# A change to a kernel

A Trainium2 kernel in Tile. Each change is traced through the code before it is run; then its result is given, and at the end why.

## The inputs

From the reference program:

~~~python
D_MODEL = 1024
BATCH = 1
SEQ = 512
DEPTH = 1
GRID_W = 64
CTX_LEN = 256
EPS = 1e-6
N_MOD = 6
SSD_HEADS = 16
SSD_HEAD_DIM = 64
SSD_INNER = SSD_HEADS * SSD_HEAD_DIM
SSD_GROUPS = 2
SSD_REP = SSD_HEADS // SSD_GROUPS
SSD_STATE = 128
SSD_CONV = 5
SSD_CHUNK = 128
SSD_XBC = SSD_INNER + 2 * SSD_GROUPS * SSD_STATE
CONV_DIM = 768
CONV_WIDTH = 31
POOL_DIM = 768
POOL_WINDOWS = (2, 4, 8, 16)
POOL_GROUPS = len(POOL_WINDOWS)
POOL_GROUP_DIM = POOL_DIM // POOL_GROUPS
POOL_OUT_DIM = D_MODEL // POOL_GROUPS
N_BRANCH = 3
FFN_HIDDEN = -(-(8 * D_MODEL) // (3 * 256)) * 256
IN_WIDTHS = (SSD_INNER, SSD_XBC, 2 * SSD_HEADS, 2 * CONV_DIM, POOL_DIM, N_BRANCH * D_MODEL)
IN_DIM = sum(IN_WIDTHS)
SPLIT_POINTS = tuple(int(v) for v in np.cumsum(IN_WIDTHS)[:-1])
kernel_name = 'hybrid_ssd_conformer_pool_dit_block'
_first_inputs = setup_inputs
~~~

The reference program's inputs, by name, type and shape:

~~~text
x: float32 [1, 512, 1024]
c: float32 [1, 1024]
ctx: float32 [1, 256, 1024]
c_ctx: float32 [1024]
w_ada: float32 [1, 1024, 6144]
b_ada: float32 [1, 6144]
norm1_g: float32 [1, 1024]
norm2_g: float32 [1, 1024]
w_in: float32 [1, 1024, 7968]
ssd_conv_w: float32 [1, 5, 1536]
ssd_conv_b: float32 [1, 1536]
ssd_a_log: float32 [1, 2, 16]
ssd_dt_bias: float32 [1, 2, 16]
ssd_d: float32 [1, 16]
ssd_norm_g: float32 [1, 1024]
ssd_w_out: float32 [1, 1024, 1024]
cv_dw_w: float32 [1, 31, 768]
cv_dw_b: float32 [1, 768]
cv_ln_g: float32 [1, 768]
cv_ln_b: float32 [1, 768]
cv_w_out: float32 [1, 768, 1024]
pool_w: float32 [1, 4, 192, 256]
pool_scale: float32 [1, 1024]
w_out: float32 [1, 1024, 1024]
ffn_w_gate: float32 [1, 1024, 2816]
ffn_w_up: float32 [1, 1024, 2816]
ffn_w_down: float32 [1, 2816, 1024]
final_g: float32 [1024]
~~~

## The kernel

This version passes the check below. Parts that the changes do not touch are left out, as marked.

~~~python
from collections import deque
from contextlib import ExitStack, contextmanager
import concourse.bass as bass
import concourse.tile as tile
from concourse import mybir
from concourse._compat import with_exitstack
F32 = mybir.dt.float32
F32R = mybir.dt.float32r
AF = mybir.ActivationFunctionType
ALU = mybir.AluOpType
P = 128
T = 512
TC = 256
KT = 8
EPS = 1e-6
NFF = 22
PLAIN_HEAD = 3
PLAIN_TAIL = 1
NW = 8
NM = 3
GATES_BEFORE_LN = 5
WOUT_HALVED = 3
CONV_STEPS_EARLY = (30, 18)
CONV_STEPS_XBC = (0, 0, 0, 1, 1, 1, 2, 2, 2, 2, 2, 2)
TAILS_KEPT_XBC = (1, 1, 1, 1, 1, 0, 0, 0, 0, 0, 0, 0)
I_CV, I_PL, I_XBC, I_Z, I_G1, I_G0 = 0, 12, 26, 38, 46, 54
VEC_FIELDS = [
# ... lines 28 to 30 left out
    ("final_g", 8),
    ("conv_b", 12),
    ("conv_w", 60),
    ("dw_b", 6),
    ("dw_w", 186),
    ("ln_g", 6),
    ("ln_b", 6),
    ("pool_s", 8),
    ("ssd_g", 8),
    ("rowmask", 4),
]
VEC_OFF = {}
_o = 0
for _n, _w in VEC_FIELDS:
    VEC_OFF[_n] = _o
    _o += _w
NVEC = _o
@with_exitstack
def hybrid_block(ctx, tc, x, cx, cck, cc, wad, wada, vec, prm, cst, inv, onehot, win, wdt, wcv, wpl, wso, wout, wgu, wdn, out):
    nc = tc.nc
    class Ordered:
        def __init__(self, engine):
            self.engine = engine
        def __getattr__(self, name):
            op = getattr(self.engine, name)
            return lambda *a, **k: tc.keep_in_program_order(op(*a, **k))
    V, S, PE = (Ordered(e) for e in (nc.vector, nc.scalar, nc.tensor))
    per = ctx.enter_context(tc.tile_pool(name="per", bufs=1))
    psum = ctx.enter_context(tc.tile_pool(name="psum", bufs=1, space=bass.MemoryType.PSUM))
    dram = ctx.enter_context(tc.tile_pool(name="dram", bufs=1, space=bass.MemoryType.DRAM))
    uid = [0]
    def nm(s):
        uid[0] += 1
        return f"{s}_{uid[0]}"
    def pt(pool, shape, tag, bufs, dt=F32):
        return pool.tile(shape, dt, tag=tag, name=nm(tag), bufs=bufs)
    def mmp():
        return pt(psum, [P, T], "mm", 3)
    def psp():
        return pt(psum, [P, T], "ps", 4)
    def tmp():
        return pt(per, [P, T], "tmp", 4)
    vec_t = per.tile([P, NVEC], F32, tag="vec", name="vec_t")
    def vc(field, i, n=1):
        o = VEC_OFF[field] + i
        return vec_t[:, o : o + n]
    ident = per.tile([P, P], F32, tag="ident", name="ident")
    inv_t = per.tile([P, 6, 8], F32, tag="inv", name="inv_t")
    prm_t = per.tile([P, 80], F32, tag="prm", name="prm_t")
    junk = per.tile([P, 1], F32, tag="junk", name="junk")
    mean = per.tile([P, P], F32, tag="mean", name="mean")
    V.memset(mean, 1.0 / 1024)
    eps_t = per.tile([P, 1], F32, tag="eps", name="eps_t")
    V.memset(eps_t, EPS)
    mod_l = per.tile([P, 48], F32, tag="modl", name="mod_l")
    mod_c = per.tile([P, 16], F32, tag="modc", name="mod_c")
    m1_l = per.tile([P, 8], F32, tag="m1l", name="m1_l")
    m1_c = per.tile([P, 8], F32, tag="m1c", name="m1_c")
    m2_l = per.tile([P, 8], F32, tag="m2l", name="m2_l")
    neg = per.tile([P, 22], F32, tag="neg", name="neg")
    lng_n, ssg_n, fin_n = neg[:, 0:6], neg[:, 6:14], neg[:, 14:22]
    def load_raw(src, n):
        raw = pt(per, [P, 1024], "wr", 3)
        nc.sync.dma_start(raw[:, :n], src)
        return raw
    def load_unit(src, n=1024, urgent=True):
        raw = load_raw(src, n)
        hi = pt(per, [P, 1024], "whi", 3, F32R)
        lo = pt(per, [P, 1024], "wlo", 3, F32R)
        with tc.high_priority():
            S.copy(hi[:, :n], raw[:, :n])
            if urgent:
                V.tensor_tensor(lo[:, :n], raw[:, :n], hi[:, :n], ALU.subtract)
        if not urgent:
            V.tensor_tensor(lo[:, :n], raw[:, :n], hi[:, :n], ALU.subtract)
        return hi, lo
    def split(dst_hi, dst_lo, src):
        S.copy(dst_hi, src)
        V.tensor_tensor(dst_lo, src, dst_hi, ALU.subtract)
    def mm3(o, w, col, rhs, first, last):
        hi, lo = w
        rh, rl = rhs
        PE.matmul(o, hi[:, col : col + P], rh, start=first, stop=False)
        PE.matmul(o, hi[:, col : col + P], rl, start=False, stop=False)
        PE.matmul(o, lo[:, col : col + P], rh, start=False, stop=last)
    def rnorm(ms, n, r, k=1.0, alloc=tmp):
        y0 = alloc()[:, :n]
        S.activation(y0, ms, AF.Abs_reciprocal_sqrt, bias=eps_t, scale=k)
        a = alloc()[:, :n]
        V.tensor_tensor(a, y0, y0, ALU.mult)
        V.scalar_tensor_tensor(a, ms, EPS / k, a, ALU.add, ALU.mult)
        V.scalar_tensor_tensor(r, a, 3.0 / k, y0, ALU.subtract, ALU.mult)
    def sq_acc(acc, src, first, n, q=None):
        if first:
            S.activation(acc[:, :n], src, AF.Square)
        else:
            q = (tmp() if q is None else q)[:, :n]
            S.activation(q, src, AF.Square)
            V.tensor_tensor(acc[:, :n], acc[:, :n], q, ALU.add)
    ph1 = ExitStack()
    f1 = ph1.enter_context(tc.tile_pool(name="f1", bufs=1))
    def slot_a(dt=F32):
        return pt(f1, [P, 2, T], "A", 3, dt)
    def slot_w(dt=F32, shape=None):
        return pt(f1, shape or [P, T], "W", NW, dt)
    def slot_m(dt=F32, shape=None):
        return pt(f1, shape or [P, T], "M", NM, dt)
    def slot_h(shape, dt=F32):
        return pt(f1, shape, "H", 2, dt)
    def slot_c(dt=F32):
        return pt(f1, [P, 1024], "C5", 4, dt)
    def slot_x(shape):
        return pt(per, shape, "X", 1)
    hh = []
    for t in range(KT):
        hh.append((pt(per, [P, T], "hh", 8, F32R), pt(per, [P, T], "hl", 8, F32R)))
    cck_t = per.tile([P, 48], F32, tag="cck", name="cck_t")
    cct = per.tile([P, KT, 32], F32, tag="cct", name="cct")
# ... lines 149 to 152 left out
    def norm_sum(tiles, n):
        acc = pt(per, [P, T], "sum", 1)
        for t, xt in enumerate(tiles):
            sq_acc(acc, xt, t == 0, n)
        ms = psp()[:, :n]
        PE.matmul(ms, mean, acc[:, :n], start=True, stop=True)
        r = acc[:, :n]
        rnorm(ms, n, r)
        return r
    def make_h(xt, r, m1, s1, hi, lo):
        V.scalar_tensor_tensor(xt, xt, m1, r, ALU.mult, ALU.mult)
        S.activation(xt, xt, AF.Identity, bias=s1)
        split(hi, lo, xt)
    xraw = slot_x([P, 2, KT, 256])
    raws = {}
    def ada_load(i):
        raws[i] = xraw[:, i // 2 % 2] if i % 2 == 0 else slot_h([P, KT, 256])
        nc.sync.dma_start(raws[i], wad[i])
    def first_load(u):
        pre.append((load_raw(win[u], 1024), mmp()))
    keep_warm = pt(psum, [P, 4, P], "y", 1)
    def warm(n):
        for i in range(n):
            PE.matmul(keep_warm[:, i % 4, :], mean, mean, start=True, stop=True)
    def ada_mm(i):
        raw = raws[i]
        o = psp()[:, 0:256]
        for k in range(KT):
            g = slice(32 * (k % 4), 32 * (k % 4) + 32)
            PE.matmul(o[g, :], cct[:, k, :], raw[:, k, :], start=k < 4, stop=k >= 4)
        sb = slot_m()[:, 0:256]
        S.copy(sb, o)
        return sb
    def ada_out(i, sb):
        tp = psp()
        for q in range(2):
            PE.matmul(tp[:, 2 * q : 2 * q + 2], sb[:, q * P : (q + 1) * P], sel[:, 0:2], start=True, stop=True)
        t3 = tp[:, 0:4].rearrange("p (q c) -> p q c", c=2)
        bi = 8 * (1 - i % 2) + i // 2 * 2
        V.tensor_tensor(mod_l[:, bi : bi + 2], t3[:, :, 0], vc("b_ada", bi, 2), ALU.add)
        nc.vector.tensor_tensor(mod_c[:, bi : bi + 2], t3[:, :, 1], vc("b_ada", bi, 2), ALU.add)
        if i % 2 == 0:
            hs = slice(i, i + 2)
            V.scalar_tensor_tensor(m1_l[:, hs], mod_l[:, bi : bi + 2], 1.0, vc("norm1_g", i, 2), ALU.add, ALU.mult)
            V.tensor_scalar(m1_l[:, hs], m1_l[:, hs], -0.5, None, ALU.mult)
    def first(us, ks):
        for u in us:
            for k in ks:
                mm3(pre[u][1], pre[u][0], k * P, hh[k], k == 0, k == KT - 1)
    def first_split(u):
        hi, lo = pt(per, [P, 1024], "whi", 3, F32R), pt(per, [P, 1024], "wlo", 3, F32R)
        split(hi, lo, pre[u][0])
        pre[u] = (hi, lo), pre[u][1]
    def h_scale(*ts):
        for t in ts:
            V.scalar_tensor_tensor(xs[t], xs[t], m1_l[:, t : t + 1], r, ALU.mult, ALU.mult)
    def h_shift(*ts):
        for t in ts:
            s1 = mod_l[:, t : t + 1]
            S.activation(hh[t][0], xs[t], AF.Identity, bias=s1)
        for t in ts:
            s1 = mod_l[:, t : t + 1]
            V.scalar_tensor_tensor(hh[t][1], xs[t], s1, hh[t][0], ALU.add, ALU.subtract)
    def h_full(*ts):
        for t in ts:
            S.activation(xs[t], xs[t], AF.Identity, bias=mod_l[:, t : t + 1])
    def dt_mm(ks, o, h):
        for k in ks:
            g = slice(32 * (k % 4), 32 * (k % 4) + 32)
            hk = h[k] if isinstance(h, list) else h[:, k, :]
            PE.matmul(o[g, :], wdt_t[:, 32 * k : 32 * k + 32], hk, start=k < 4, stop=k >= 4)
# ... lines 224 to 247 left out
    PE.matmul(ms, mean, acc, start=True, stop=True)
# ... lines 249 to 288 left out
    V, S, PE = nc.vector, nc.scalar, nc.tensor
# ... lines 290 to 298 left out
    def drain(gen):
        for _ in gen:
            pass
    @contextmanager
    def later(n):
        keep = tc.cur_priority
        tc.cur_priority = keep + n
        yield
        tc.cur_priority = keep
    def win_tile(i, bank=mmp):
        if pre:
            return pre.pop(0)
        w = load_unit(win[i])
        o = bank()
        for k in range(KT):
            mm3(o, w, k * P, hh[k], k == 0, k == KT - 1)
        return o
    mrg = dram.tile([P, KT, 2, T], F32, name="mrg")
    gat = dram.tile([P, KT, 2, T], F32, name="gat")
    zd = dram.tile([P, KT, T], F32, name="zd")
    yd = dram.tile([P, KT, T], F32, name="yd")
    ud = dram.tile([P, 6, T], F32, name="ud")
    ltd = dram.tile([2, P, T], F32, name="ltd")
    def spill_tile(i, dst, silu):
        o = win_tile(i)
        sp = tmp()
        if silu:
            S.activation(sp, o, AF.Silu)
        else:
            S.copy(sp, o)
        nc.sync.dma_start(dst, sp)
    acc_cv = [slot_a() for _ in range(3)]
    def acv(j):
        return acc_cv[j // 2][:, j % 2, :]
    def conv31(j):
        pads, accs = [], []
        for e in range(2):
            i = 2 * j + e
            flat = pt(f1, [P, 711], "U", 2)
            pad = flat.rearrange("p (r w) -> p r w", w=79)
            nc.gpsimd.memset(pad[:, :, 0:15], 0.0)
            nc.sync.dma_start(pad[:, 0:8, 15:79], ud[:, i, :].rearrange("p (r w) -> p r w", w=64))
            def tap(k, flat=flat):
                return flat[:, k : k + 632].rearrange("p (r w) -> p r w", w=79)[:, :, 0:64]
            acc = acv(i).rearrange("p (r w) -> p r w", w=64)
# ... lines 344 to 352 left out
    convs = deque()
    def conv_steps(n, ins=None):
        with ExitStack() as st:
            st.enter_context(later(100000))
            if ins is not None:
                st.enter_context(tc.issue_after(ins.ins))
            while n and convs:
                if next(convs[0], 0) == 0:
                    convs.popleft()
                else:
                    n -= 1
    def slot_u():
        return pt(f1, [P, 711], "U", 2)[:, 0:T]
# ... lines 366 to 371 left out
        PE.matmul(mu, mean, acc, start=True, stop=True)
# ... lines 373 to 376 left out
        PE.matmul(var, mean, acc, start=True, stop=True)
# ... lines 378 to 381 left out
    def glu_pair(j):
        for i in (2 * j, 2 * j + 1):
            ob = win_tile(I_CV + 2 * i)
            sg = tmp()
            S.activation(sg, ob, AF.Sigmoid)
            oa = win_tile(I_CV + 2 * i + 1)
            V.tensor_tensor(sg, oa, sg, ALU.mult)
            nc.sync.dma_start(ud[:, i, :], sg)
        convs.append(conv31(j))
    xc = slot_x([P, 4, 1024])
    def pool_tile(i, o, res):
# ... lines 393 to 401 left out
        d3 = dst.rearrange("p (r w) -> p r w", w=64)
        def shift_add(r0, r1, d):
            V.tensor_tensor(pad[:, r0:r1, :], pad[:, r0:r1, :], pad[:, r0 + d : r1 + d, :], ALU.add)
        def put(sl, src):
            n = sl.stop - sl.start
            V.tensor_tensor(d3[sl], src, inv_t[sl, i, :].unsqueeze(2).to_broadcast([n, 8, 64]), ALU.mult)
# ... lines 408 to 436 left out
        hi, lo = p[:, 0:T], p[:, T : 2 * T]
# ... lines 438 to 440 left out
    def ctx_norm():
        x3 = xc[:, 0:2, :].rearrange("p a (t n) -> p (a t) n", n=TC)
        nc.sync.dma_start(x3, cx)
        xs_c = [x3[:, t, :] for t in range(KT)]
        r = norm_sum(xs_c, TC)
        hq = [slot_h([P, 4, 2, TC], F32R) for _ in range(2)]
        for t in range(KT):
            h = hq[t // 4][:, t % 4]
            make_h(xs_c[t], r, m1_c[:, t : t + 1], mod_c[:, t : t + 1], h[:, 0, :], h[:, 1, :])
            hc.append((h[:, 0, :], h[:, 1, :]))
    def pool_all():
        plp, waiting = [], []
        def run_pooled():
            f, m, sg = waiting.pop(0)
            f(m, sg)
        for half in range(2):
            for i in range(3 * half, 3 * half + 3):
                pool_tile(i, win_tile(I_PL + 7 * half + i - 3 * half), plp)
                if waiting:
                    run_pooled()
            praw = load_raw(wpl[half], 1024)
            pw = []
            for e in range(2):
                hi, lo = slot_w(F32R), slot_w(F32R)
                split(hi, lo, praw[:, e * T : (e + 1) * T])
                pw.append((hi, lo))
            def pooled(m, sg, pw=pw):
                oy = psp()
                for q, kt in enumerate(((0, 1), (1, 2), (3, 4), (4, 5))[m // 2]):
                    col = q * 256 + (m % 2) * P
                    mm3(oy, pw[(m // 2) % 2], col, plp[kt], q == 0, q == 1)
                gp = tmp()
                V.scalar_tensor_tensor(gp, oy, vc("pool_s", m), sg, ALU.mult, ALU.mult)
                nc.sync.dma_start(mrg[:, m, 0, :], gp)
            for m in range(4 * half, 4 * half + 4):
                o = win_tile(I_PL + 7 * half + 3 + m - 4 * half)
                sg = tmp()
                S.activation(sg, o, AF.Sigmoid)
                waiting.append((pooled, m, sg))
                if len(waiting) > 1:
                    run_pooled()
        run_pooled()
# ... lines 483 to 491 left out
    conv_steps(CONV_STEPS_EARLY[1])
    oc = psp()[:, :TC]
    dt_mm(range(KT), oc, xc[:, 0:2, :].rearrange("p a (t n) -> p (a t) n", n=TC))
    dts = f1.tile([P, 6, 32], F32, tag="dts", name="dts")
    dte = f1.tile([P, 14, 32], F32, tag="dte", name="dte")
    wdec = f1.tile([P, 6, 32], F32, tag="wdec", name="wdec")
    tri = slot_w(shape=[P, 4, P])
    nc.sync.dma_start(tri, cst[:, 1:5, :])
    u_inc, l_inc, s_gt, s_lt = (tri[:, i, :] for i in range(4))
    misc = slot_w()
    dta = misc[:, 0:192].rearrange("p (d z h) -> p d z h", d=2, h=16)
    lnd = misc[:, 192:320].rearrange("p (d z h) -> p d z h", d=2, h=16)
    ea = misc[:, 320:352]
    ones = misc[:, 384:512]
    V.memset(ones, 1.0)
    lt = [f1.tile([P, T], F32R, tag=f"lt{d}", name=f"lt{d}") for d in range(2)]
    rt = f1.tile([P, T], F32R, tag="rt", name="rt")
    rs = f1.tile([P, T], F32, tag="rs", name="rs")
    msk = f1.tile([P, P], mybir.dt.int32, tag="msk", name="msk")
    nc.sync.dma_start(rs, onehot)
    V.tensor_copy(msk, s_gt)
    def dt_all():
        n = 192
        dtrc = slot_w()[:, :TC]
        S.copy(dtrc, oc)
        pst = psp()
        for z in range(6):
            src = dtr[:, z * P : (z + 1) * P] if z < 4 else dtrc[:, (z - 4) * P : (z - 3) * P]
            PE.matmul(pst[:, z * 32 : (z + 1) * 32], src, sel, start=True, stop=True)
        v = slot_w()[:, :n]
        V.tensor_tensor(
            v.rearrange("p (z c) -> p z c", c=32),
            pst[:, :n].rearrange("p (z c) -> p z c", c=32),
            prm_t[:, 0:32].unsqueeze(1).to_broadcast([P, 6, 32]),
            ALU.add,
        )
        e = slot_w()[:, :n]
        V.scalar_tensor_tensor(e, v, -1.0, v, ALU.mult, ALU.max)
        S.activation(e, e, AF.Exp, scale=-1.0)
# ... lines 531 to 534 left out
        V.tensor_tensor(e, e, q, ALU.mult)
        t2 = slot_w()[:, :n]
        V.tensor_tensor(t2, e, e, ALU.mult)
        V.tensor_scalar(q, t2, 1.0 / 19, None, ALU.mult)
        for c in (17, 15, 13, 11, 9, 7, 5, 3):
            V.scalar_tensor_tensor(q, q, 1.0 / c, t2, ALU.add, ALU.mult)
        V.scalar_tensor_tensor(q, q, 1.0, e, ALU.add, ALU.mult)
        V.tensor_scalar(v, v, 0.0, None, ALU.max)
        V.scalar_tensor_tensor(dts.rearrange("p z c -> p (z c)"), q, 2.0, v, ALU.mult, ALU.add)
        d4 = dts.rearrange("p z (d h) -> p d z h", d=2)
        ea4 = ea.rearrange("p (d h) -> p d h", d=2)
        for d in range(2):
            V.scalar_tensor_tensor(
                dta[:, d], d4[:, d], -1.0, ea4[:, d].unsqueeze(1).to_broadcast([P, 6, 16]), ALU.mult, ALU.mult
            )
            V.tensor_scalar(lnd[:, d], d4[:, d, 0:4], 1e-37, None, ALU.max)
        lflat = misc[:, 192:320]
        S.activation(lflat, lflat, AF.Ln)
        V.tensor_scalar(lflat, lflat, -1.0, None, ALU.mult)
        pc = psp()
        p3 = pc[:, :448].rearrange("p (z c) -> p z c", c=32)
        for d, (inc, st) in enumerate(((u_inc, s_gt), (l_inc, s_lt))):
            hs = slice(16 * d, 16 * d + 16)
            PE.matmul(p3[:, 0:4, hs], inc, dta[:, d, 0:4], start=True, stop=True)
            PE.matmul(p3[:, 4:10, hs], st, dta[:, d], start=True, stop=False)
            PE.matmul(p3[:, 8 + d, hs], ones, dta[:, d, 5 - d], start=False, stop=True)
        PE.matmul(
            p3[:, 10:14, :].rearrange("p z (d h) -> p z d h", d=2),
            ones,
            dta[:, :, 0:4].rearrange("p d z h -> p z d h"),
            start=True,
            stop=True,
        )
        S.activation(dte.rearrange("p z c -> p (z c)"), pc[:, :448], AF.Exp)
        V.tensor_tensor(wdec, dts, dte[:, 4:10, :], ALU.mult)
        for d, inc in enumerate((u_inc, l_inc)):
            pads = []
            for src in (dta, lnd):
                ap = slot_m(shape=[P, 4, P])
                nc.gpsimd.memset(ap, 0.0)
                ap5 = ap.rearrange("p z (u j) -> p (z u) j", j=32)
                s5 = src[:, d, 0:4, :].rearrange("p z (u j) -> p (z u) j", j=4)
                V.tensor_copy(ap5[:, :, 0:4], s5)
                V.tensor_copy(ap5[:, :, 4:8], s5)
                pads.append(ap)
            pl = psp()
            for flat in (True, False):
                for z in range(4):
                    zs = slice(z * P, (z + 1) * P)
                    if flat:
                        PE.matmul(pl[:, zs], pads[0][:, z, :], inc, start=z == 0, stop=z == 3)
                    else:
                        PE.matmul(pl[:, zs], pads[1][:, z, :], ident, start=False, stop=z == 3, skip_group_check=True)
                hi = slot_w(F32R)
                lo = slot_w(F32R)
                S.copy(hi, pl)
                V.tensor_tensor(lo, pl, hi, ALU.subtract)
                if flat:
                    hm = slot_w()
                    S.activation(hm, hi, AF.Identity, scale=vc("rowmask", 0))
                    V.scalar_tensor_tensor(hm, lo, vc("rowmask", 1), hm, ALU.mult, ALU.add)
                    nc.sync.dma_start(ltd[d], hm)
                else:
                    hm = slot_w()
                    S.activation(hm, hi, AF.Identity, bias=vc("rowmask", 2 + d), scale=vc("rowmask", 0))
                    V.scalar_tensor_tensor(lt[d], lo, vc("rowmask", 1), hm, ALU.mult, ALU.add)
    dt_all()
    glu_pair(2)
    pool_all()
    bt = f1.tile([P, 2, T], F32, tag="bt", name="bt")
    ct = f1.tile([P, 2, T], F32, tag="ct", name="ct")
    btok = f1.tile([P, 4, 2, P], F32, tag="btok", name="btok")
    btokc = slot_w(shape=[P, 2, 2, P])
    xtok = slot_x([P, 4, 1024])
    pinit = f1.tile([P, 2, 1024], F32, tag="pinit", name="pinit")
    mark = [V.tensor_copy(junk, eps_t)]
    def conv5(i, pad, n):
        a = slot_c()
        S.activation(a[:, 0:n], pad[:, 0:n], AF.Identity, bias=vc("conv_b", i), scale=vc("conv_w", i * 5))
        for k in range(1, 5):
            tap = V.scalar_tensor_tensor(
                a[:, 0:n], pad[:, k : n + k], vc("conv_w", i * 5 + k), a[:, 0:n], ALU.mult, ALU.add
            )
            mark.append(tap)
        return a
# ... lines 620 to 686 left out
    msq = f1.tile([P, 2, T], F32, tag="msq", name="msq")
    def ssd_gen(g):
        gs = slice(g * 512, (g + 1) * 512)
        prun = slot_h([P, 4, 512])
        def h3(ap):
            return ap.rearrange("p (h c) -> p h c", c=64)
        def bc(ap):
            return ap.unsqueeze(2).to_broadcast([P, 8, 64])
        def heads(d):
            return slice(16 * d + 8 * g, 16 * d + 8 * g + 8)
        def step(d, z, src, dst):
            xw = slot_w()
            V.tensor_tensor(h3(xw), h3(xtok[:, z, gs]), bc(wdec[:, z, heads(d)]), ALU.mult)
            sp = psp()
            PE.matmul(sp, btok[:, z, g, :], xw, start=True, stop=True)
            V.tensor_tensor(h3(dst), h3(src), bc(dte[:, 10 + z, heads(d)]), ALU.mult)
            V.tensor_tensor(dst, dst, sp, ALU.add)
        pb = {3: pinit[:, 1, gs]}
        for z in (3, 2, 1):
            pb[z - 1] = prun[:, z - 1, :]
            step(1, z, pb[z], pb[z - 1])
        yield
        pf = pinit[:, 0, gs]
        for z in range(4):
            zs = slice(z * P, (z + 1) * P)
            zc = slot_w(shape=[P, 4, P])
            nc.sync.dma_start(zc, zd[:, 4 * g : 4 * g + 4, zs])
            for d in range(2):
                for uu in (2 * g, 2 * g + 1):
                    r0 = 32 * uu + 8 + 2 * d
                    nc.sync.dma_start(
                        rs[r0 : r0 + 2, :].rearrange("i (j l) -> i j l", l=P),
                        ltd[d, 32 * uu : 32 * uu + 8, zs].rearrange("(i j) l -> i j l", i=2),
                    )
            hs = slice(64 * g, 64 * g + 64)
            S.copy(rt[hs, :], rs[hs, :])
            cb = psp()
            PE.matmul(cb[:, :P], bt[:, g, zs], ct[:, g, zs], start=True, stop=True)
            cbs = pt(f1, [P, P], "cbs", 1)
            S.copy(cbs, cb[:, :P])
            cbd = pt(f1, [P, 16], "cbd", 2)
            junk = pt(f1, [P, P], "cbj", 1)
            V.tensor_tensor_reduce(junk, cbs, ident, 1.0, 0.0, ALU.mult, ALU.add, cbd[:, 8:9])
            V.scalar_tensor_tensor(
                cbd[:, 0:8], dts[:, z, heads(1)], cbd[:, 8:9], prm_t[:, 64 + 8 * g : 72 + 8 * g], ALU.mult, ALU.add
            )
            xd = slot_w()
            nc.gpsimd.tensor_tensor(h3(xd), h3(xtok[:, z, gs]), bc(cbd[:, 0:8]), ALU.mult)
            v = slot_w()
            yo = psp()
            PE.matmul(yo, ct[:, g, zs], pf, start=True, stop=True)
            V.tensor_tensor(h3(v), h3(yo), bc(dte[:, z, heads(0)]), ALU.mult)
            v2 = slot_w()
            yo = psp()
            PE.matmul(yo, ct[:, g, zs], pb[z], start=True, stop=True)
            V.tensor_tensor(h3(v2), h3(yo), bc(dte[:, z, heads(1)]), ALU.mult)
            V.tensor_tensor(v, v, xd, ALU.add)
            V.tensor_tensor(v, v, v2, ALU.add)
            if z < 3:
                dst = prun[:, 3, :] if z % 2 == 0 else pinit[:, 0, gs]
                step(0, z, pf, dst)
                pf = dst
            y = pt(psum, [P, 4, P], "y", 1)
            for q in range(4):
                PE.matmul(
                    y[:, q, :], v[:, q * P : (q + 1) * P], ident, start=q == 0, stop=False, is_transpose=True
                )
            dps = [[], []]
            for d in range(2):
                for u in range(2):
                    rows = slice(64 * g + 32 * u, 64 * g + 32 * u + 32)
                    dps[u].append(psp())
                    PE.matmul(dps[u][d], lt[d][rows, zs], rt[rows, :], start=True, stop=True)
            for u in range(2):
                dp = dps[u]
                d3 = [q.rearrange("p (j l) -> p j l", l=P) for q in dp]
                V.copy_predicated(d3[0], msk.unsqueeze(1).to_broadcast([P, 4, P]), d3[1])
                wt = slot_m(shape=[P, 4, P])
                S.activation(wt.rearrange("p j l -> p (j l)"), dp[0], AF.Exp)
                V.tensor_tensor(wt, wt, cbs.unsqueeze(1).to_broadcast([P, 4, P]), ALU.mult)
                for j in range(4):
                    hg = 4 * u + j
                    ps = slice(64 * (hg % 2), 64 * (hg % 2) + 64)
                    PE.matmul(
                        y[ps, hg // 2, :],
                        xtok[:, z, g * 512 + hg * 64 : g * 512 + hg * 64 + 64],
                        wt[:, j, :],
                        start=False,
                        stop=hg > 5,
                    )
            V.tensor_tensor(zc, y, zc, ALU.mult)
            sq = slot_w(shape=[P, 4, P])
            S.activation(sq, zc, AF.Square)
            V.tensor_tensor(sq[:, 0:2, :], sq[:, 0:2, :], sq[:, 2:4, :], ALU.add)
            V.tensor_tensor(sq[:, 0, :], sq[:, 0, :], sq[:, 1, :], ALU.add)
            ms = psp()
            PE.matmul(ms[:, :P], mean, sq[:, 0, :], start=True, stop=True)
            S.copy(msq[:, g, zs], ms[:, :P])
            nc.sync.dma_start(yd[:, 4 * g : 4 * g + 4, zs], zc)
            yield
    silb = [None]
    def load_sil(t):
        nc.sync.dma_start(t, cc[0:1, :].to_broadcast([P, 1024]))
        tc.keep_in_program_order(S.activation(t, t, AF.Silu))
        silb[0] = t
# ... lines 792 to 794 left out
    def ada(n=1):
        for _ in range(n):
            if not adas:
                return
            chunk, t = adas.popleft()
            raw = load_raw(wada[(chunk - 2) * 8 + t], 1024)
            i = chunk * 8 + t
            V.tensor_tensor_reduce(
                raw, raw, silb[0], 1.0, vc("b_ada", i), ALU.mult, ALU.add, mod_l[:, i : i + 1]
            )
# ... lines 805 to 811 left out
    def gate_tiles(ms):
        for m in ms:
            spill_tile(I_G1 + m, gat[:, m, 1, :], False)
            ada(1)
            spill_tile(I_G0 + m, gat[:, m, 0, :], False)
            ada(1)
# ... lines 818 to 854 left out
        hi, lo = pt(per, [P, T], "hh", 8, F32R), pt(per, [P, T], "hl", 8, F32R)
# ... lines 856 to 882 left out
    def project(o, ws, rhs, sl):
        n = sum(kn for _, kn in ws)
        q = 0
        for w, kn in ws:
            for k in range(kn):
                mm3(o[:, sl], w, k * P, tuple(a[:, sl] for a in rhs[q]), q == 0, q == n - 1)
                q += 1
    def residual(m, o, gate, base, sl, q, ms=None):
        V.scalar_tensor_tensor(x1[:, m, sl], o[:, sl], gate, base[:, sl], ALU.mult, ALU.add)
        if ms is None:
            sq_acc(acc[:, sl], x1[:, m, sl], m == 0, sl.stop - sl.start, q)
        else:
            S.activation(q[:, sl], x1[:, m, sl], AF.Square)
            PE.matmul(ms, mean, q[:, sl], start=False, stop=True)
    def rms_head(sl):
        ms = psp()[:, : sl.stop - sl.start]
        PE.matmul(ms, mean, acc[:, sl], start=True, stop=False)
        return ms
    def rms_tail(ms, sl):
        rnorm(ms, sl.stop - sl.start, acc[:, sl])
    def wout_tile(m):
        if m % 2 == 0:
            xp.append(slot_a())
            nc.sync.dma_start(xp[-1], x[:, m : m + 2, :])
        return load_unit(wout[m]), mmp()
# ... lines 908 to 912 left out
    def prescale(m, sl):
        if m % 2 == 0 and sl.start == 0:
            up.append(slot_c())
        u = up[m // 2][:, (m % 2) * T : (m % 2 + 1) * T]
        S.activation(u[:, sl], x1[:, m, sl], AF.Copy, scale=m2_l[:, m : m + 1])
# ... lines 918 to 932 left out
    def h2_half(ms, sl):
        rms_tail(ms, sl)
        for t in range(KT):
            u = up[t // 2][:, (t % 2) * T : (t % 2 + 1) * T][:, sl]
            s1 = mod_l[:, 24 + t : 25 + t]
            V.tensor_tensor(u, u, acc[:, sl], ALU.mult)
            S.activation(h2[t][0][:, sl], u, AF.Identity, bias=s1)
            V.scalar_tensor_tensor(h2[t][1][:, sl], u, s1, h2[t][0][:, sl], ALU.add, ALU.subtract)
# ... lines 941 to 950 left out
    f2 = ctx.enter_context(tc.tile_pool(name="f2", bufs=1))
    def ffn_unit(u):
        w = load_unit(wgu[u // 2, :, (u % 2) * 1024 : (u % 2 + 1) * 1024], urgent=u > 2)
        return w, mmp() if u > 2 else psp()
# ... lines 955 to 960 left out
        for (_, lo), o in first:
# ... lines 962 to 964 left out
    def plain(u):
        if u < 3:
            return first[u][1]
        w, o = ffn_unit(u)
        project(o, [(w, KT)], h2, whole[0])
        return o
    def gated(up, sg):
        h = pt(f2, [P, T], "hid", NFF)
        V.tensor_tensor(h, up, sg, ALU.mult)
        hid.append(h)
    def plain_pair(i):
        sg = tmp()
        S.activation(sg, plain(2 * i), AF.Silu)
        gated(plain(2 * i + 1), sg)
    H = T // 2
    left, right = slice(0, H), slice(H, T)
    def half_tiles(k0, sl):
        return [tuple(a[:, sl] for a in h2[k0 + k]) for k in range(4)]
    def quad(tag, bufs, dt=F32):
        return pt(f2, [P, 4, H], tag, bufs, dt)
# ... lines 985 to 991 left out
        def put(dst, fn):
            for q in range(2):
                V.tensor_tensor(dst[:, 2 * q : 2 * q + 2, :], *fn(q), ALU.subtract)
            hi, lo = quad("T", 8, F32R), quad("T", 8, F32R)
            split(hi, lo, dst)
            made.append([(hi[:, k, :], lo[:, k, :]) for k in range(4)])
            return dst
# ... lines 999 to 1003 left out
    def fast_pair(i):
        g, u = (load_raw(wgu[i, :, e * 1024 : (e + 1) * 1024], 1024) for e in range(2))
        c = slice(0, T), slice(T, 2 * T)
        sa, sb = pt(f2, [P, 2 * T], "S", 2), pt(f2, [P, 2 * T], "S", 2)
        def parts(src, n, tag=None):
            if tag is None:
                hi, lo = pt(per, [P, 1024], "whi", 3, F32R), pt(per, [P, 1024], "wlo", 3, F32R)
            else:
                hi, lo = pt(f2, [P, 1024], "shi", 4, F32R), pt(f2, [P, 1024], "slo", 4, F32R)
            split(hi[:, :n], lo[:, :n], src)
            return hi, lo
# ... lines 1015 to 1020 left out
        wt = parts(sb, 1024, 1)
# ... lines 1022 to 1024 left out
        def product(o, w, base, rhs, first):
            for k in range(4):
                cs = slice(base + k * P, base + (k + 1) * P)
                for n, (x, y) in enumerate(((w[0], 0), (w[0], 1), (w[1], 0))):
                    PE.matmul(
                        o[:, left], x[:, cs], rhs[k][y],
                        start=first and k + n == 0, stop=k == 3 and n == 2, skip_group_check=True,
                    )
        def p1():
            product(b1, wa, 0, x11, True)
            with tc.high_priority():
                S.copy(gt[:, left], b1[:, left])
        def p7():
            product(b2, ws, 0, d3, True)
            with tc.high_priority():
                S.copy(ut[:, right], b2[:, left])
        def p6():
            product(b1, ws, T, d2, False)
            with tc.high_priority():
                S.copy(ut[:, left], b1[:, left])
        def p2():
            product(b3, wa, T, x21, True)
            with tc.high_priority():
                V.tensor_tensor(gt[:, left], gt[:, left], b3[:, left], ALU.add)
                S.activation(gt[:, left], gt[:, left], AF.Silu)
        def p5():
            product(b1, wt, 0, d1, False)
            with tc.high_priority():
                V.tensor_tensor(ut[:, right], ut[:, right], b1[:, left], ALU.add)
        def p4():
            product(b2, wu, 0, d4, False)
            with tc.high_priority():
                V.tensor_tensor(ut[:, left], ut[:, left], b2[:, left], ALU.add)
        def p3():
            product(b1, wt, T, x22, False)
            with tc.high_priority():
                S.activation(gt[:, right], b1[:, left], AF.Silu)
                gated(ut, gt)
# ... lines 1063 to 1065 left out
    d3, d1, d2, d4 = token_sums()
# ... lines 1067 to 1069 left out
    load_sil(f2.tile([P, 1024], F32, tag="sil", name="sil_f"))
# ... lines 1071 to 1083 left out
    hs = []
# ... lines 1085 to 1116 left out
def _layout(inputs):
    import numpy as np
    f = {k: np.asarray(v) for k, v in inputs.items()}
    def ch(v):
        v = np.asarray(v).reshape(-1, P)
        return v.T
    def act(a):
        return np.ascontiguousarray(a.T.reshape(-1, P, a.shape[0]).transpose(1, 0, 2))
    def tiles(w):
        k, n = w.shape
        t = w.reshape(k // P, P, n // P, P).transpose(2, 1, 0, 3)
        return np.ascontiguousarray(t.reshape(n // P, P, k))
    d = {}
    d["x"] = act(f["x"][0])
    d["cx"] = act(f["ctx"][0])
    cck = np.stack([f["c"][0], f["c_ctx"]], axis=1).reshape(KT, P, 2).transpose(1, 0, 2).reshape(P, 16)
    sel = (np.arange(P)[:, None] % 32 == np.arange(32)[None, :]).astype(np.float32)
    d["cck"] = np.ascontiguousarray(np.concatenate([cck, sel], axis=1))
    wa = f["w_ada"][0][:, :2048].reshape(KT, P, 2, 4, 256).transpose(3, 2, 1, 0, 4)[:, ::-1]
    d["wad"] = np.ascontiguousarray(wa).reshape(8, P, KT, 256)
    d["cc"] = np.ascontiguousarray(np.stack([f["c"][0], f["c_ctx"]]))
    d["wada"] = np.ascontiguousarray(f["w_ada"][0][:, 2048:].T.reshape(32, P, 1024))
    k = np.arange(P)
    rowmask = np.zeros((P, 4), np.float32)
    rowmask[:, 0] = (k % 32) < 4
    rowmask[:, 1] = ((k % 32) >= 4) & ((k % 32) < 8)
    rowmask[:, 2] = ((k % 32) >= 8) & ((k % 32) < 10)
    rowmask[:, 3] = ((k % 32) >= 10) & ((k % 32) < 12)
    cw = f["ssd_conv_w"][0].reshape(5, 12, P).transpose(2, 1, 0).reshape(P, 60)
    dw = f["cv_dw_w"][0].reshape(31, 6, P).transpose(2, 1, 0).reshape(P, 186)
    cols = [
        ch(f["b_ada"]), ch(f["norm1_g"]), ch(f["norm2_g"]), ch(f["final_g"]), ch(f["ssd_conv_b"]), cw,
        ch(f["cv_dw_b"]), dw, ch(f["cv_ln_g"]), ch(f["cv_ln_b"]), ch(f["pool_scale"]), ch(f["ssd_norm_g"]), rowmask,
    ]
    d["vec"] = np.ascontiguousarray(np.concatenate(cols, axis=1))
    row = np.concatenate([f["ssd_dt_bias"].reshape(-1), f["ssd_a_log"].reshape(-1), f["ssd_d"].reshape(-1)])
    d["prm"] = np.ascontiguousarray(np.broadcast_to(row, (P, 80)))
    kk, ll = k[:, None], k[None, :]
    d["cst"] = np.ascontiguousarray(
        np.stack([kk == ll, kk <= ll, kk >= ll, kk > ll, kk < ll], axis=1).astype(np.float32)
    )
    pos = np.arange(8)
    inv = np.zeros((P, 6, 8), np.float32)
    for i in range(6):
        for half in range(2):
            w = (2, 4, 8, 16)[(i * P + half * 64) // 192]
            lo = w // 2
            cnt = np.clip(pos - lo + w, 0, 8) - np.clip(pos - lo, 0, 8)
            inv[half * 64 : half * 64 + 64, i, :] = np.float32(1.0) / cnt.astype(np.float32)
    d["inv"] = inv
    oh = np.zeros((P, 4, P), np.float32)
    for u in range(4):
        for j in range(4):
            oh[32 * u + j, j, :] = -1.0
            oh[32 * u + 4 + j, j, :] = -1.0
    d["onehot"] = oh.reshape(P, 512)
    wt = f["w_in"][0]
    cv = 2592
    order = []
    for i in range(6):
        order += [cv + 768 + i * P, cv + i * P]
    for half in range(2):
        order += [4128 + i * P for i in range(3 * half, 3 * half + 3)]
        order += [4896 + 2048 + i * P for i in range(4 * half, 4 * half + 4)]
    order += [1024 + i * P for i in (8, 9, 10, 11, 0, 1, 2, 3, 4, 5, 6, 7)]
    order += [i * P for i in range(8)]
    order += [4896 + 1024 + i * P for i in range(8)]
    order += [4896 + i * P for i in range(8)]
    win = np.empty((len(order), P, 1024), np.float32)
    for i, o in enumerate(order):
        win[i] = wt[:, o : o + P].reshape(8, P, P).transpose(1, 0, 2).reshape(P, 1024)
    d["win"] = win
    d["wdt"] = np.ascontiguousarray(wt[:, 2560:2592].reshape(8, P, 32).transpose(1, 0, 2).reshape(P, 256))
    d["wcv"] = tiles(f["cv_w_out"][0])
    pw = f["pool_w"][0]
    wpl = np.zeros((2, P, 4, 256), np.float32)
    for g in range(4):
        full = np.zeros((2, P, 256), np.float32)
        if g % 2 == 0:
            full.reshape(256, 256)[:192] = pw[g]
        else:
            full.reshape(256, 256)[64:] = pw[g]
        for q in range(2):
            wpl[g // 2, :, (g % 2) * 2 + q, :] = full[q]
    d["wpl"] = wpl.reshape(2, P, 1024)
    d["wso"] = tiles(f["ssd_w_out"][0])
    d["wout"] = tiles(f["w_out"][0])
    d["wgu"] = np.ascontiguousarray(np.concatenate([tiles(f["ffn_w_gate"][0]), tiles(f["ffn_w_up"][0])], axis=2))
    d["wdn"] = tiles(f["ffn_w_down"][0])
    return d
_ORDER = [
    "x", "cx", "cck", "cc", "wad", "wada", "vec", "prm", "cst", "inv", "onehot", "win", "wdt", "wcv", "wpl", "wso", "wout", "wgu", "wdn",
]
def kernel(**inputs):
    import numpy as np
    import concourse.bacc as bacc
    from concourse.bass_utils import run_bass_kernel_spmd
    d = _layout(inputs)
    nc = bacc.Bacc("TRN2", target_bir_lowering=False, num_devices=1, dynamic_dma_scratch_size=1024)
    arrays, args = {}, []
    for name in _ORDER:
        a = np.ascontiguousarray(d[name])
        arrays[f"in_{name}_dram"] = a
        args.append(
            nc.dram_tensor(f"in_{name}_dram", a.shape, mybir.dt.from_np(a.dtype), kind="ExternalInput").ap()
        )
    args.append(nc.dram_tensor("out_0_dram", (P, KT, T), F32, kind="ExternalOutput").ap())
    with tile.TileContext(nc) as tc:
        hybrid_block(tc, *args)
    r = run_bass_kernel_spmd(nc, [arrays], core_ids=[0])
    o = np.asarray(r.results[0]["out_0_dram"])
    return np.ascontiguousarray(o.transpose(2, 1, 0).reshape(1, T, 1024))
~~~

## The check

Each version is built for the chip and then run in the instruction-level simulator with its race detector on. The run must end, and the outputs must be finite and agree with the reference within bounds. A version can fail by a data race, a semaphore race, a deadlock, NaN or inf, wrong values, a read of memory that it has not written, or a refusal by the build. The simulator fills memory that was never written with NaN and refuses most reads of bytes that still belong to an earlier tile. Tile gives a tile its slot at its first write; tiles of one tag take their slots in the order in which the code first writes them, while other ready work may be reordered; a deadlock over slots is found when the kernel is built.

## Change 1, to the kernel above

~~~diff
--- before.py
+++ after.py
@@ -37,7 +37,6 @@
     ("ln_b", 6),
     ("pool_s", 8),
     ("ssd_g", 8),
-    ("rowmask", 4),
 ]
 VEC_OFF = {}
 _o = 0
@@ -46,7 +45,7 @@
     _o += _w
 NVEC = _o
 @with_exitstack
-def hybrid_block(ctx, tc, x, cx, cck, cc, wad, wada, vec, prm, cst, inv, onehot, win, wdt, wcv, wpl, wso, wout, wgu, wdn, out):
+def hybrid_block(ctx, tc, x, cx, cck, cc, wad, wada, vec, prm, cst, inv, win, wdt, wcv, wpl, wso, wout, wgu, wdn, out):
     nc = tc.nc
     class Ordered:
         def __init__(self, engine):
@@ -318,7 +317,7 @@
     zd = dram.tile([P, KT, T], F32, name="zd")
     yd = dram.tile([P, KT, T], F32, name="yd")
     ud = dram.tile([P, 6, T], F32, name="ud")
-    ltd = dram.tile([2, P, T], F32, name="ltd")
+    cumd = dram.tile([2, 4, 16, P], F32, name="cumd")
     def spill_tile(i, dst, silu):
         o = win_tile(i)
         sp = tmp()
@@ -504,11 +503,8 @@
     ea = misc[:, 320:352]
     ones = misc[:, 384:512]
     V.memset(ones, 1.0)
-    lt = [f1.tile([P, T], F32R, tag=f"lt{d}", name=f"lt{d}") for d in range(2)]
-    rt = f1.tile([P, T], F32R, tag="rt", name="rt")
-    rs = f1.tile([P, T], F32, tag="rs", name="rs")
+    sbias = f1.tile([P, 4, 32], F32, tag="sbias", name="sbias")
     msk = f1.tile([P, P], mybir.dt.int32, tag="msk", name="msk")
-    nc.sync.dma_start(rs, onehot)
     V.tensor_copy(msk, s_gt)
     def dt_all():
         n = 192
@@ -550,7 +546,6 @@
             V.tensor_scalar(lnd[:, d], d4[:, d, 0:4], 1e-37, None, ALU.max)
         lflat = misc[:, 192:320]
         S.activation(lflat, lflat, AF.Ln)
-        V.tensor_scalar(lflat, lflat, -1.0, None, ALU.mult)
         pc = psp()
         p3 = pc[:, :448].rearrange("p (z c) -> p z c", c=32)
         for d, (inc, st) in enumerate(((u_inc, s_gt), (l_inc, s_lt))):
@@ -568,36 +563,14 @@
         S.activation(dte.rearrange("p z c -> p (z c)"), pc[:, :448], AF.Exp)
         V.tensor_tensor(wdec, dts, dte[:, 4:10, :], ALU.mult)
         for d, inc in enumerate((u_inc, l_inc)):
-            pads = []
-            for src in (dta, lnd):
-                ap = slot_m(shape=[P, 4, P])
-                nc.gpsimd.memset(ap, 0.0)
-                ap5 = ap.rearrange("p z (u j) -> p (z u) j", j=32)
-                s5 = src[:, d, 0:4, :].rearrange("p z (u j) -> p (z u) j", j=4)
-                V.tensor_copy(ap5[:, :, 0:4], s5)
-                V.tensor_copy(ap5[:, :, 4:8], s5)
-                pads.append(ap)
-            pl = psp()
-            for flat in (True, False):
-                for z in range(4):
-                    zs = slice(z * P, (z + 1) * P)
-                    if flat:
-                        PE.matmul(pl[:, zs], pads[0][:, z, :], inc, start=z == 0, stop=z == 3)
-                    else:
-                        PE.matmul(pl[:, zs], pads[1][:, z, :], ident, start=False, stop=z == 3, skip_group_check=True)
-                hi = slot_w(F32R)
-                lo = slot_w(F32R)
-                S.copy(hi, pl)
-                V.tensor_tensor(lo, pl, hi, ALU.subtract)
-                if flat:
-                    hm = slot_w()
-                    S.activation(hm, hi, AF.Identity, scale=vc("rowmask", 0))
-                    V.scalar_tensor_tensor(hm, lo, vc("rowmask", 1), hm, ALU.mult, ALU.add)
-                    nc.sync.dma_start(ltd[d], hm)
-                else:
-                    hm = slot_w()
-                    S.activation(hm, hi, AF.Identity, bias=vc("rowmask", 2 + d), scale=vc("rowmask", 0))
-                    V.scalar_tensor_tensor(lt[d], lo, vc("rowmask", 1), hm, ALU.mult, ALU.add)
+            hs = slice(16 * d, 16 * d + 16)
+            V.tensor_tensor(sbias[:, :, hs], lnd[:, d], p3[:, 0:4, hs], ALU.subtract)
+            pl = psp()[0:16, :]
+            for z in range(4):
+                PE.matmul(pl[:, z * P : (z + 1) * P], dta[:, d, z, :], inc, start=z == 0, stop=z == 3)
+            row = slot_w()[0:16, :]
+            S.copy(row, pl)
+            nc.sync.dma_start(cumd[d].rearrange("z h l -> h z l"), row.rearrange("h (z l) -> h z l", l=P))
     dt_all()
     glu_pair(2)
     pool_all()
@@ -711,15 +684,13 @@
             zs = slice(z * P, (z + 1) * P)
             zc = slot_w(shape=[P, 4, P])
             nc.sync.dma_start(zc, zd[:, 4 * g : 4 * g + 4, zs])
+            dec = []
             for d in range(2):
-                for uu in (2 * g, 2 * g + 1):
-                    r0 = 32 * uu + 8 + 2 * d
-                    nc.sync.dma_start(
-                        rs[r0 : r0 + 2, :].rearrange("i (j l) -> i j l", l=P),
-                        ltd[d, 32 * uu : 32 * uu + 8, zs].rearrange("(i j) l -> i j l", i=2),
-                    )
-            hs = slice(64 * g, 64 * g + 64)
-            S.copy(rt[hs, :], rs[hs, :])
+                dec.append(pt(f1, [P, 8, P], "E", 4))
+                nc.sync.dma_start(
+                    dec[d].rearrange("p h l -> p (h l)"),
+                    cumd[d : d + 1, z, 8 * g : 8 * g + 8, :].rearrange("d h l -> d (h l)").to_broadcast([P, 1024]),
+                )
             cb = psp()
             PE.matmul(cb[:, :P], bt[:, g, zs], ct[:, g, zs], start=True, stop=True)
             cbs = pt(f1, [P, P], "cbs", 1)
@@ -751,29 +722,23 @@
                 PE.matmul(
                     y[:, q, :], v[:, q * P : (q + 1) * P], ident, start=q == 0, stop=False, is_transpose=True
                 )
-            dps = [[], []]
             for d in range(2):
-                for u in range(2):
-                    rows = slice(64 * g + 32 * u, 64 * g + 32 * u + 32)
-                    dps[u].append(psp())
-                    PE.matmul(dps[u][d], lt[d][rows, zs], rt[rows, :], start=True, stop=True)
-            for u in range(2):
-                dp = dps[u]
-                d3 = [q.rearrange("p (j l) -> p j l", l=P) for q in dp]
-                V.copy_predicated(d3[0], msk.unsqueeze(1).to_broadcast([P, 4, P]), d3[1])
-                wt = slot_m(shape=[P, 4, P])
-                S.activation(wt.rearrange("p j l -> p (j l)"), dp[0], AF.Exp)
-                V.tensor_tensor(wt, wt, cbs.unsqueeze(1).to_broadcast([P, 4, P]), ALU.mult)
-                for j in range(4):
-                    hg = 4 * u + j
-                    ps = slice(64 * (hg % 2), 64 * (hg % 2) + 64)
-                    PE.matmul(
-                        y[ps, hg // 2, :],
-                        xtok[:, z, g * 512 + hg * 64 : g * 512 + hg * 64 + 64],
-                        wt[:, j, :],
-                        start=False,
-                        stop=hg > 5,
-                    )
+                for j in range(8):
+                    c = 16 * d + 8 * g + j
+                    S.activation(dec[d][:, j, :], dec[d][:, j, :], AF.Identity, bias=sbias[:, z, c : c + 1])
+            wt = dec[0]
+            V.copy_predicated(wt, msk.unsqueeze(1).to_broadcast([P, 8, P]), dec[1])
+            wf = wt.rearrange("p h l -> p (h l)")
+            S.activation(wf, wf, AF.Exp)
+            V.tensor_tensor(wt, wt, cbs.unsqueeze(1).to_broadcast([P, 8, P]), ALU.mult)
+            for j in range(8):
+                PE.matmul(
+                    y[64 * (j % 2) : 64 * (j % 2) + 64, j // 2, :],
+                    xtok[:, z, g * 512 + j * 64 : g * 512 + j * 64 + 64],
+                    wt[:, j, :],
+                    start=False,
+                    stop=j > 5,
+                )
             V.tensor_tensor(zc, y, zc, ALU.mult)
             sq = slot_w(shape=[P, 4, P])
             S.activation(sq, zc, AF.Square)
@@ -1137,16 +1102,11 @@
     d["cc"] = np.ascontiguousarray(np.stack([f["c"][0], f["c_ctx"]]))
     d["wada"] = np.ascontiguousarray(f["w_ada"][0][:, 2048:].T.reshape(32, P, 1024))
     k = np.arange(P)
-    rowmask = np.zeros((P, 4), np.float32)
-    rowmask[:, 0] = (k % 32) < 4
-    rowmask[:, 1] = ((k % 32) >= 4) & ((k % 32) < 8)
-    rowmask[:, 2] = ((k % 32) >= 8) & ((k % 32) < 10)
-    rowmask[:, 3] = ((k % 32) >= 10) & ((k % 32) < 12)
     cw = f["ssd_conv_w"][0].reshape(5, 12, P).transpose(2, 1, 0).reshape(P, 60)
     dw = f["cv_dw_w"][0].reshape(31, 6, P).transpose(2, 1, 0).reshape(P, 186)
     cols = [
         ch(f["b_ada"]), ch(f["norm1_g"]), ch(f["norm2_g"]), ch(f["final_g"]), ch(f["ssd_conv_b"]), cw,
-        ch(f["cv_dw_b"]), dw, ch(f["cv_ln_g"]), ch(f["cv_ln_b"]), ch(f["pool_scale"]), ch(f["ssd_norm_g"]), rowmask,
+        ch(f["cv_dw_b"]), dw, ch(f["cv_ln_g"]), ch(f["cv_ln_b"]), ch(f["pool_scale"]), ch(f["ssd_norm_g"]),
     ]
     d["vec"] = np.ascontiguousarray(np.concatenate(cols, axis=1))
     row = np.concatenate([f["ssd_dt_bias"].reshape(-1), f["ssd_a_log"].reshape(-1), f["ssd_d"].reshape(-1)])
@@ -1164,12 +1124,6 @@
             cnt = np.clip(pos - lo + w, 0, 8) - np.clip(pos - lo, 0, 8)
             inv[half * 64 : half * 64 + 64, i, :] = np.float32(1.0) / cnt.astype(np.float32)
     d["inv"] = inv
-    oh = np.zeros((P, 4, P), np.float32)
-    for u in range(4):
-        for j in range(4):
-            oh[32 * u + j, j, :] = -1.0
-            oh[32 * u + 4 + j, j, :] = -1.0
-    d["onehot"] = oh.reshape(P, 512)
     wt = f["w_in"][0]
     cv = 2592
     order = []
@@ -1205,7 +1159,7 @@
     d["wdn"] = tiles(f["ffn_w_down"][0])
     return d
 _ORDER = [
-    "x", "cx", "cck", "cc", "wad", "wada", "vec", "prm", "cst", "inv", "onehot", "win", "wdt", "wcv", "wpl", "wso", "wout", "wgu", "wdn",
+    "x", "cx", "cck", "cc", "wad", "wada", "vec", "prm", "cst", "inv", "win", "wdt", "wcv", "wpl", "wso", "wout", "wgu", "wdn",
 ]
 def kernel(**inputs):
     import numpy as np
~~~

### Trace

1. Hunks in order.
- `VEC_FIELDS` and `_layout`: field `rowmask` goes, so NVEC falls by 4.
- Signature, `_ORDER`, `_layout`: input `onehot` goes.
- DRAM `ltd [2,P,T]` becomes `cumd [2,4,16,P]`.
- SBUF `lt0`, `lt1`, `rt`, `rs` and the onehot DMA go; `sbias [P,4,32]` comes.
- `dt_all`: the negation of `lflat` goes. The pads, split and mask block goes (tags M, W, ps); a subtract into `sbias`, four small matmuls, a copy and a DMA to `cumd` come.
- `ssd_gen`: the `rs` DMAs and `rt` copy become two broadcast DMAs into tag "E" (4 slots of [P,8,P]). The `dps` matmuls (4 ps slots) become 16 biased activations. The predicated copy, Exp, multiply and eight y matmuls run on [P,8,P].

2. Host layout against kernel. `rowmask` was the last field, so no other `VEC_OFF` moves, and `cols` loses the same 4 columns at its end. `onehot` leaves both the signature and `_ORDER` at the same position, so `args` still line up. No printed use of `rowmask`, `lt`, `rt`, `rs` or `ltd` remains after the edit.

3. Does the sign convention survive the removed negation? `dta` is -dt·exp(a_log). `PE.matmul(p3[:, 0:4, hs], inc, dta[:, d, 0:4], ...)` gives cum[token, z, h]. `V.tensor_tensor(sbias[:, :, hs], lnd[:, d], p3[:, 0:4, hs], ALU.subtract)` gives ln dt[s] - cum[s]. The broadcast tile holds cum[l]; adding the bias gives cum[l] - cum[s] + ln dt[s], the exponent wanted. The old -1 entries of `onehot` needed the negated log; the new form needs the plain one. The signs agree.

4. Shapes and legality of that subtract. `lnd[:, d]` is [P,4,16], p3's slice is [P,4,16] and `sbias[:, :, hs]` is [P,4,16]. One tensor input is in PSUM and the other in SBUF, which the Trainium skill's PSUM page allows VectorE. Columns 0–15 are written at d=0 and 16–31 at d=1, so all 32 exist before `sbias[:, z, c : c + 1]`, whose c runs from 0 (d=0, g=0, j=0) to 31 (d=1, g=1, j=7).

5. Is p3[:,0:4] still whole when read? The later `start=True` matmuls into `pc` clear bits, not data, and address other columns or the other d's heads. ScalarE's Exp and VectorE's subtract both read that bank; Tile's bank tracking serializes two engines within one tensor. `pc` lives until d=1's subtract while two `pl` slots are taken: pst, pc, pl, pl fit four "ps" slots, with pst released once v is formed. Nothing here waits on a later allocation.

6. The transposed cumulative sum. lhsT `dta[:, d, z, :]` is [128,16], rhs `inc` [128,128], so out is [16,128] at columns z·128. For z=0 `start` clears the 2 KiB bank in quadrant 0; for z=1, 2 and 3 the bits of those columns are clear, so each overwrites. All 512 columns on 16 partitions are written before `S.copy(row, pl)`. Only rows 0–15 of the W slot are written and only those are read by the DMA, so no NaN fill enters.

7. The DMA layouts. Destination `cumd[d].rearrange("z h l -> h z l")` is [16,4,128], as is the source. In the reader, `cumd[d : d + 1, z, 8 * g : 8 * g + 8, :]` is [1,8,128], contiguous as 1024 values, then broadcast over 128 partitions; a repeated source is legal. For g=1, z=3, d=1 it covers heads 8–15 of the last block: in bounds. Could it run before `cumd` is written? `cumd` is a pool tile in DRAM, so the read depends on the write and waits for its completion semaphore.

8. Mask and overflow. For s≤l the forward exponent is a sum of negative dta plus ln dt; for s>l `msk` (k>l) selects dec[1], where suffix sums give l..s-1, again nonpositive. The other triangle may hold large positive sums, but `V.copy_predicated(wt, ...)` precedes `S.activation(wf, wf, AF.Exp)`. lnd is at least ln 1e-37, about -85. No inf arises. The diagonal takes the forward value, and the backward diagonal still arrives through `cbd`.

9. Head pairing in y. `wt[:, j, :]` is head 8g+j, `xtok` column g·512+j·64 is the same head, and partitions 64·(j%2), slot j//2 reproduce the old `hg` formula. j=0 gives partitions 0–63 of slot 0; j=7 gives 64–127 of slot 3. The transposes still clear the bank at q==0 and set the bits by fp32 writes, so `start=False` accumulates.

10. In-place steps. Each `S.activation(dec[d][:, j, :], ...)` reads and writes one 128-column piece; the 16 pieces cover both tiles. Copy, Exp and multiply follow as RAW edges that Tile tracks. `wt` is fp32 SBUF with an int32 mask, all 128 partitions; no operand starts in another quadrant.

11. Slots of "E". Each step takes two of the four slots, so two steps fill them and the next step reuses the first pair. The first tile's last reader is the j=7 matmul of its step, the second's is the predicated copy, both earlier in code than the next step's DMA and needing no later E tile. If the two groups alternate by `yield`, each step still closes its own pair. W only loses allocations (hi, lo and hm give way to one `row`); M loses pads and wt. No cycle forms.

12. SBUF growth: E adds 16384 B and sbias 512; four 2 KiB tiles free 8192, a net of +8704 B. Printed tiles come to roughly 102 KB in `per` and 111 KB in `f1` before the change, so about 222 KB after. With `dynamic_dma_scratch_size=1024` the active 224 KiB leaves about 228 KB. Tiles in left-out lines (`dtr` and others) are not visible, so the exact total cannot be formed; the printed lines show no overflow.

13. Weighing. The algebra, bounds, initialisation and ordering close on printed lines. The riskiest new access is the broadcast read of `cumd`, closed by Tile's dependency on `nc.sync.dma_start(cumd[d]...)` and by that DMA covering every z, h and l. SBUF space is the residual doubt. The forecast is that the version will pass.

Verdict before the run: it passes the check (chance of passing: 83 in 100).

### Result

The version passed the check. It also gave the right result on a Trainium2 chip.

## Why change 1 passed

A near version produced NaN or inf:

~~~text
NonfiniteError: dt.float32@E_609_3945_set:[[1024, 128], [1, 128]]_acted has 6993 nonfinite elements, 42.681884765625%
~~~

From that version to this one:

~~~diff
--- before.py
+++ after.py
@@ -726,7 +726,9 @@
                 for j in range(8):
                     c = 16 * d + 8 * g + j
-                    S.activation(dec[d][:, j, :], dec[d][:, j, :], AF.Exp, bias=sbias[:, z, c : c + 1])
+                    S.activation(dec[d][:, j, :], dec[d][:, j, :], AF.Identity, bias=sbias[:, z, c : c + 1])
             wt = dec[0]
             V.copy_predicated(wt, msk.unsqueeze(1).to_broadcast([P, 8, P]), dec[1])
+            wf = wt.rearrange("p h l -> p (h l)")
+            S.activation(wf, wf, AF.Exp)
             V.tensor_tensor(wt, wt, cbs.unsqueeze(1).to_broadcast([P, 8, P]), ALU.mult)
             for j in range(8):
~~~

The likeliest break was the exponent. For each head the tile holds cum[l] - cum[s] + ln dt[s] over all 128 × 128 pairs. On one triangle this is a sum of negative `dta` terms plus a log; on the other, the sum is positive and can exceed fp32's range under Exp.

`V.copy_predicated(wt, msk...)` replaces the s > l triangle of `dec[0]` with the backward values. Only afterwards does `S.activation(wf, wf, AF.Exp)` run; the earlier activations are `AF.Identity`, so the unwanted sums stay finite.

The near version ran `AF.Exp` with the bias inside the loop, before the select. Its message names a tile of tag E with 128 partitions of 1024 and an activated write. 6993 at 42.681884765625% means 16384 elements, one 128 × 128 head slice. A strict triangle has 8128, so the count fits overflow across most of one. Which direction's tile is meant, the message does not say.

The old kernel also selected first: `V.copy_predicated(d3[0], ...)`, then Exp on `dp[0]`. The rule comes from the message: the check refuses nonfinite results of an activation, even ones that a later select would overwrite. By the code the near version's select drops both bad triangles, so a chip would likely have given finite output; not run.

The trace in hindsight. Step 8 decided it: it saw that the other triangle "may hold large positive sums" and that the select precedes Exp, which is exactly what the near version lacks. 

Recounted: 16384 + 512 - 8192 = 8704 bytes in step 12. Step 5's four slots omit `oc`, also of tag "ps", but `S.copy(dtrc, oc)` frees it before the last `pl` is needed.

Step 12 rested partly on left-out lines; the pass settles that the space suffices. Step 13 ranked the `cumd` broadcast as riskiest; the run shows no fault there, and the near version broke at Exp instead.

To carry over. When a masked exponential is rewritten, check that the select comes before Exp, because the discarded triangle can overflow and this check refuses nonfinite results of an activation even if a later copy overwrites them.
